# A change to a kernel

A Trainium2 kernel in raw Bass for eight cores. Each change is traced through the code before it is run; then its result is given, and at the end why.

## The inputs

From the reference program:

~~~python
D_MODEL = 1024
BATCH = 8
SEQ = 2048
DEPTH = 1
MLA_HEADS = D_MODEL // 128
QK_NOPE_DIM = 64
QK_ROPE_DIM = 32
V_HEAD_DIM = 64
Q_LORA_RANK = 3 * D_MODEL // 8
KV_LORA_RANK = D_MODEL // 4
MLA_WIDTH = MLA_HEADS * V_HEAD_DIM
CONV_CHANNELS = D_MODEL - MLA_WIDTH
CONV_WIDTH = 31
ROPE_THETA = 10000.0
Q_BLOCK = 128
N_EXPERTS = 16
CAPACITY_FACTOR = 2
D_FF_EXPERT = 2 * D_MODEL
IN_COLS = Q_LORA_RANK + KV_LORA_RANK + QK_ROPE_DIM + 2 * CONV_CHANNELS
DEEPNORM_ALPHA = (2.0 * DEPTH) ** 0.25
DEEPNORM_BETA = (8.0 * DEPTH) ** -0.25
LN_EPS = 1e-5
RMS_EPS = 1e-6
def setup_inputs(seed: int = 0) -> dict:
    key = jax.random.key(seed)
    ks = jax.random.split(key, 24)
    f32 = jnp.float32
    L = DEPTH
    def nrm(k, shape, scale):
        return jax.random.normal(k, shape, f32) * scale
    def gain(k, shape):
        return 1.0 + 0.02 * jax.random.normal(k, shape, f32)
    x = jax.random.normal(ks[0], (BATCH, SEQ, D_MODEL), f32)
    offsets = jax.random.randint(ks[1], (BATCH, 1), 0, 64, dtype=jnp.int32)
    positions = jnp.arange(SEQ, dtype=jnp.int32)[None, :] + offsets
    return {
        "x": x,
        "positions": positions,
        "emb_ln_g": gain(ks[2], (D_MODEL,)),
        "emb_ln_b": nrm(ks[3], (D_MODEL,), 0.02),
        "w_in": nrm(ks[4], (L, D_MODEL, IN_COLS), D_MODEL ** -0.5),
        "q_norm_g": gain(ks[5], (L, Q_LORA_RANK)),
        "w_qb": nrm(ks[6], (L, Q_LORA_RANK, MLA_HEADS * (QK_NOPE_DIM + QK_ROPE_DIM)), Q_LORA_RANK ** -0.5),
        "kv_norm_g": gain(ks[7], (L, KV_LORA_RANK)),
        "w_kvb": nrm(ks[8], (L, KV_LORA_RANK, MLA_HEADS * (QK_NOPE_DIM + V_HEAD_DIM)), KV_LORA_RANK ** -0.5),
        "conv_w": nrm(ks[9], (L, CONV_WIDTH, CONV_CHANNELS), CONV_WIDTH ** -0.5),
        "conv_b": nrm(ks[10], (L, CONV_CHANNELS), 0.02),
        "conv_ln_g": gain(ks[11], (L, CONV_CHANNELS)),
        "conv_ln_b": nrm(ks[12], (L, CONV_CHANNELS), 0.02),
        "w_o": nrm(ks[13], (L, MLA_WIDTH + CONV_CHANNELS, D_MODEL), D_MODEL ** -0.5 * DEEPNORM_BETA),
        "ln1_g": gain(ks[14], (L, D_MODEL)),
        "ln1_b": nrm(ks[15], (L, D_MODEL), 0.02),
        "w_router": nrm(ks[16], (L, D_MODEL, N_EXPERTS), D_MODEL ** -0.5),
        "w_gate": nrm(ks[17], (L, N_EXPERTS, D_MODEL, D_FF_EXPERT), D_MODEL ** -0.5),
        "w_up": nrm(ks[18], (L, N_EXPERTS, D_MODEL, D_FF_EXPERT), D_MODEL ** -0.5),
        "w_down": nrm(ks[19], (L, N_EXPERTS, D_FF_EXPERT, D_MODEL), D_FF_EXPERT ** -0.5 * DEEPNORM_BETA),
        "ln2_g": gain(ks[20], (L, D_MODEL)),
        "ln2_b": nrm(ks[21], (L, D_MODEL), 0.02),
    }
~~~

## The kernel

This version passes the check below. Parts that the changes do not touch are left out, as marked.

~~~python
import contextlib
import numpy as np
import ml_dtypes
import concourse.bass as bass
import concourse.mybir as mybir
from concourse.bass_utils import run_bass_kernel_spmd
F32 = mybir.dt.float32
BF16 = mybir.dt.bfloat16
I32 = mybir.dt.int32
AF = mybir.ActivationFunctionType
ALU = mybir.AluOpType
AX = mybir.AxisListType
S = 2048
D = 1024
NT = 16
H = 8
E = 16
# ... lines 18 to 20 left out
LN_EPS = 1e-5
RMS_EPS = 1e-6
# ... lines 23 to 26 left out
FG = 512
NCH = FF // FG
FPC = FG // 128
NWB = 5
PRE = [c for c in range(E * NCH) if c % 16 in (2, 5, 8, 11, 14)]
class Arena:
    LO = 16512
    HI = 229344
    def __init__(self, nc):
        self.nc = nc
        self.free = [(self.LO, self.HI)]
# ... lines 38 to 52 stand in the diff
                return t
        raise RuntimeError("SBUF arena out of memory for %s (%d bytes) free=%s" % (name, nbytes, self.free))
    def release(self, *tiles):
        for t in tiles:
            self.pending.append(self.live.pop(id(t)))
    def flush(self):
        segs = sorted(self.free + self.pending)
        self.pending = []
        out = []
        for lo, hi in segs:
            if lo == hi:
                continue
            if out and out[-1][1] == lo:
                out[-1] = (out[-1][0], hi)
            else:
                out.append((lo, hi))
        self.free = out
def build():
    nc = bass.Bass("TRN2", target_bir_lowering=False)
    ar = Arena(nc)
    st = contextlib.ExitStack()
    def sem(name):
        return st.enter_context(nc.semaphore(name))
    def din(name, shape, dtype=F32):
# ... lines 77 to 82 stand in the diff
    qg_d = din("q_norm_g", [128, 3])
    wqb_d = din("w_qb", [384, 768])
    kvg_d = din("kv_norm_g", [128, 2])
    wkvb_d = din("w_kvb", [256, 1024])
    cw_d = din("conv_w", [128, 4 * 31])
    cb_d = din("conv_b", [128, 4])
    clg_d = din("conv_ln_g", [128, 4])
    clb_d = din("conv_ln_b", [128, 4])
    wo_d = din("w_o", [D, D])
    g1_d = din("ln1_g", [128, D])
    b1_d = din("ln1_b", [128, D])
    wr_d = din("w_router", [D, E])
    g1pk_d = din("ln1_g_pk", [128, 8])
    b1pk_d = din("ln1_b_pk", [128, 8])
    wgu_d = din("w_gu", [E * NCH, 128, 16 * FG])
    wd_d = din("w_down", [E * NCH, 128, FPC * D])
    g2_d = din("ln2_g", [128, D])
    b2_d = din("ln2_b", [128, D])
    c_identf_d = din("c_identf", [128, 128])
    c_identb_d = din("c_identb", [128, 128], BF16)
    c_iota_d = din("c_iota", [128, 256])
    c_ustr_d = din("c_ustr", [128, 128], BF16)
# ... lines 105 to 109 left out
    wgu_s = nc.dram_tensor("w_gu_bf16", [len(PRE), 128, 16 * FG], BF16).ap()
    wd_s = nc.dram_tensor("w_down_bf16", [len(PRE), 128, FPC * D], BF16).ap()
    pst = [nc.alloc_psum_tensor("ps%d" % i, [128, 1024], F32) for i in range(4)]
    def bank(i):
        return pst[i // 2][:, (i % 2) * 512:(i % 2 + 1) * 512]
    def bankb(i):
        return pst[i // 2].bitcast(BF16)[:, (i % 2) * 1024:(i % 2 + 1) * 1024]
    def gate(e, ends):
        for s_, v_ in ends:
            e.wait_ge(s_, v_)
    def ln_tiles(nm, nrot):
        return [dict(st=ar.alloc(nm + "st", [128, 2, 6], F32), mv=ar.alloc(nm + "mv", [128, 2], F32), sd=ar.alloc(nm + "sd", [128, 1], F32),
                     rs=ar.alloc(nm + "rs", [128, 1], F32), nm=ar.alloc(nm + "nm", [128, 1], F32)) for _ in range(nrot)]
    def ln_free(lst):
        for d_ in lst:
            ar.release(d_["st"], d_["mv"], d_["sd"], d_["rs"], d_["nm"])
    identf = ar.alloc("identf", [128, 128], F32)
    identb = ar.alloc("identb", [128, 128], BF16)
    onesf = ar.alloc("onesf", [128, 128], F32)
    onesb = ar.alloc("onesb", [128, 128], BF16)
    iota_c = ar.alloc("iota_c", [128, 256], F32)
    ustr = ar.alloc("ustr", [128, 128], BF16)
    epsln = ar.alloc("epsln", [128, 1], F32)
    epsrms = ar.alloc("epsrms", [128, 1], F32)
    wq_f = ar.alloc("wq_f", [128, 3, 768], F32)
    wkv_f = ar.alloc("wkv_f", [128, 2, 1024], F32)
    qg = ar.alloc("qg", [128, 3], F32)
    kvg = ar.alloc("kvg", [128, 2], F32)
    Wq2 = ar.alloc("Wq2", [128, 3, 8, 128], BF16)
    Wk2 = ar.alloc("Wk2", [128, 2, 8, 64], BF16)
# ... lines 140 to 145 stand in the diff
    rt1 = ar.alloc("rt1", [128, 512], F32)
# ... lines 147 to 232 stand in the diff
            sc = qg[:, k:k + 1]
            e.tensor_scalar(out=Wq2[:, k, :, 64:96], in0=src[:, :, 64:96], scalar1=sc, scalar2=None, op0=ALU.mult).then_inc(dve_wp, 1)
            e.tensor_scalar(out=Wq2[:, k, :, 0:64], in0=src[:, :, 0:64], scalar1=sc, scalar2=None, op0=ALU.mult).then_inc(dve_wp, 1)
            e.tensor_scalar(out=Wq2[:, k, :, 96:112], in0=src[:, :, 80:96], scalar1=sc, scalar2=-1.0, op0=ALU.mult, op1=ALU.mult).then_inc(dve_wp, 1)
            e.tensor_scalar(out=Wq2[:, k, :, 112:128], in0=src[:, :, 64:80], scalar1=sc, scalar2=None, op0=ALU.mult).then_inc(dve_wp, 1)
        for k in range(2):
            src = wkv_f[:, k, :].rearrange("p (h c) -> p h c", c=128)
            sc = kvg[:, k:k + 1]
            e.tensor_scalar(out=Wk2[:, k, :, :], in0=src[:, :, 0:64], scalar1=sc, scalar2=None, op0=ALU.mult).then_inc(dve_wp, 1)
            e.tensor_scalar(out=Wv[:, k, :, :], in0=src[:, :, 64:128], scalar1=sc, scalar2=None, op0=ALU.mult).then_inc(dve_wp, 1)
        e.wait_ge(ld_pos, 32)
        e.tensor_copy(out=ang[:], in_=pos_i[:]).then_inc(dve_rr, 1)
        e.wait_ge(dve_rr, 1)
        e.tensor_scalar(out=ang[:], in0=ang[:], scalar1=invf[:], scalar2=None, op0=ALU.mult).then_inc(dve_rr, 1)
        for i, shift in enumerate((0.0, PI / 2.0)):
            n = 2 + 10 * i
            e.wait_ge(dve_rr, n)
            e.tensor_scalar(out=rt0[:], in0=ang[:], scalar1=shift, scalar2=1.0 / TWO_PI, op0=ALU.add, op1=ALU.mult).then_inc(dve_rr, 1)
            e.wait_ge(dve_rr, n + 1)
            e.tensor_copy(out=rti[:], in_=rt0[:]).then_inc(dve_rr, 1)
            e.wait_ge(dve_rr, n + 2)
            e.tensor_copy(out=rt0[:], in_=rti[:]).then_inc(dve_rr, 1)
            if i > 0:
                e.wait_ge(act_sin, i)
            e.tensor_scalar(out=rt1[:], in0=ang[:], scalar1=shift, scalar2=None, op0=ALU.add).then_inc(dve_rr, 1)
            e.wait_ge(dve_rr, n + 4)
            e.scalar_tensor_tensor(out=rt1[:], in0=rt0[:], scalar=-TWO_PI, in1=rt1[:], op0=ALU.mult, op1=ALU.add).then_inc(dve_rr, 1)
            e.wait_ge(dve_rr, n + 5)
            e.tensor_scalar(out=rt0[:], in0=rt1[:], scalar1=PI, scalar2=None, op0=ALU.is_gt).then_inc(dve_rr, 1)
            e.wait_ge(dve_rr, n + 6)
            e.scalar_tensor_tensor(out=rt1[:], in0=rt0[:], scalar=-TWO_PI, in1=rt1[:], op0=ALU.mult, op1=ALU.add).then_inc(dve_rr, 1)
            e.wait_ge(dve_rr, n + 7)
            e.tensor_scalar(out=rt0[:], in0=rt1[:], scalar1=-PI, scalar2=None, op0=ALU.is_lt).then_inc(dve_rr, 1)
            e.wait_ge(dve_rr, n + 8)
# ... lines 267 to 444 stand in the diff
            e.wait_ge(pe_stat, 4 * b + 4)
            e.tensor_scalar(out=cmean[pb][:], in0=bank(s1), scalar1=1.0 / 512.0, scalar2=None, op0=ALU.mult).then_inc(dve_nb, 1)
            e.wait_ge(dve_nb, 3 * b + 1)
            e.tensor_tensor(out=cm2[pb][:], in0=cmean[pb][:], in1=cmean[pb][:], op=ALU.mult).then_inc(dve_nb, 1)
            e.wait_ge(dve_nb, 3 * b + 2)
            e.scalar_tensor_tensor(out=cm2[pb][:], in0=bank(s1 + 1), scalar=1.0 / 512.0, in1=cm2[pb][:], op0=ALU.mult, op1=ALU.subtract).then_inc(dve_nb, 1)
            for m in range(4):
                n = 4 * b + m
# ... lines 453 to 460 stand in the diff
    vaug = ar.alloc("vaug", [128, NT, 8, 65], BF16)
    cqb = ar.alloc("cqb", [128, 3, 512], BF16)
    ckvb = ar.alloc("ckvb", [128, 2, 512], BF16)
    cqn = [ar.alloc("cqn", [128, 3, 512], BF16) for _ in range(2)]
    ckvn = [ar.alloc("ckvn", [128, 2, 512], BF16) for _ in range(2)]
    sqq = [ar.alloc("sqq", [128, 512], F32) for _ in range(2)]
    rq = ar.alloc("rq", [128, 512], F32)
    rk = ar.alloc("rk", [128, 512], F32)
    t1 = ar.alloc("t1", [96, 512], F32)
# ... lines 470 to 501 left out
    def pe_s2(e):
        gate(e, end_s1)
        e.wait_ge(dve_wl, 2)
        for kind, b in phases:
            if kind == "P":
                for c in range(6):
# ... lines 508 to 525 left out
                    if c >= 1:
# ... lines 527 to 529 left out
                        if j < 3:
                            if j == 0 and b >= 1:
                                e.wait_ge(act_rq, b)
                            e.matmul(bank(2), lhsT=onesf[:], rhs=sqq[n % 2][:], start=(j == 0), stop=(j == 2)).then_inc(pe_ss, 1)
                        else:
                            if j == 3 and b >= 1:
                                e.wait_ge(act_rk, b)
                            e.matmul(bank(3), lhsT=onesf[:], rhs=sqq[n % 2][:], start=(j == 3), stop=(j == 4)).then_inc(pe_ss, 1)
# ... lines 538 to 732 left out
    g0 = ar.alloc("g0", [128, D], F32)
    b0 = ar.alloc("b0", [128, D], F32)
# ... lines 735 to 743 left out
    NRX = 7
# ... lines 745 to 788 left out
    def sp_s5(e):
# ... lines 790 to 795 left out
        for t in range(NRX):
            e.dma_start(out=xt5[t][:], in_=x_d[t * 128:(t + 1) * 128, :]).then_inc(ld_xb[t], 16)
        for t in range(NT):
            if t + NRX < NT:
                e.wait_ge(dve_z, 2 * t + 2)
                e.dma_start(out=xt5[t % NRX][:], in_=x_d[(t + NRX) * 128:(t + NRX + 1) * 128, :]).then_inc(ld_xb[t % NRX], 16)
            e.wait_ge(pool_r, 2 * t + 2)
            e.dma_start(out=macc[t * 128:(t + 1) * 128, :], in_=r1[t % 2][:]).then_inc(st_macc[t % 2], 16)
    def pool_s5(e):
        gate(e, end_s4)
        e.wait_ge(dve_p5, 7)
        for it in range(2, NT + 6):
            t = it - 2
            if 0 <= t < NT:
                xt = xt5[t % NRX]
                e.wait_ge(act_bxn, t + 1)
                e.tensor_tensor(out=xt[:], in0=xt[:], in1=g0[:], op=ALU.mult).then_inc(pool_xg, 1)
            t = it - 6
            if 0 <= t < NT:
                r_ = r1[t % 2]
                e.wait_ge(act_zn, t + 1)
                if t >= 2:
                    e.wait_ge(st_macc[t % 2], 16 * (t // 2))
                e.tensor_tensor(out=r_[:], in0=zt[t % NRZ][:], in1=g1[:], op=ALU.mult).then_inc(pool_r, 1)
                e.wait_ge(pool_r, 2 * t + 1)
                e.tensor_tensor(out=r_[:], in0=r_[:], in1=b1[:], op=ALU.add).then_inc(pool_r, 1)
# ... lines 822 to 827 stand in the diff
        e.wait_ge(ld_wo, 16)
        e.wait_ge(dve_p5, 16)
        for it in range(2, NT + 7):
            t = it - 2
            if 0 <= t < NT:
                if t >= 2:
                    e.wait_ge(dve_z, 2 * (t - 1))
                for half in range(2):
                    pw = bank(2 * (t % 2) + half)
                    hs = slice(half * 512, (half + 1) * 512)
                    for k in range(8):
                        src = attnT[:, k, t * 128:(t + 1) * 128] if k < 4 else convT[:, k - 4, t * 128:(t + 1) * 128]
                        e.matmul(pw, lhsT=src, rhs=wo[:, k, hs], start=(k == 0), stop=False)
                    e.matmul(pw, lhsT=onesb[0:1, :], rhs=bh[0:1, hs], start=False, stop=False)
                    e.matmul(pw, lhsT=onesb[0:1, :], rhs=bl[0:1, hs], start=False, stop=True).then_inc(pe_wo, 1)
# ... lines 843 to 851 left out
            if 0 <= t < NT:
# ... lines 853 to 858 left out
                e.matmul(lgb[p], lhsT=onesf[0:1, :], rhs=brow[:], start=False, stop=True).then_inc(pe_lg, 1)
    def act_s5(e):
        gate(e, end_s4)
        for it in range(NT + 8):
            t = it
            if t < NT:
                T = lnB[t % NRL]
                e.wait_ge(dve_bag, t + 1)
                e.activation(out=T["sd"][:], in_=T["mv"][:, 1:2], func=AF.Ln, bias=epsln[:], scale=1.0).then_inc(act_bln, 1)
                e.wait_ge(act_bln, t + 1)
                e.activation(out=T["rs"][:], in_=T["sd"][:], func=AF.Exp, scale=-0.5).then_inc(act_brs, 1)
            t = it - 4
            if 0 <= t < NT:
                T = lnC[t % NRL]
                e.wait_ge(dve_cag, t + 1)
                e.activation(out=T["sd"][:], in_=T["mv"][:, 1:2], func=AF.Ln, bias=epsln[:], scale=1.0).then_inc(act_cl, 1)
                e.wait_ge(act_cl, t + 1)
                e.activation(out=T["rs"][:], in_=T["sd"][:], func=AF.Exp, scale=-0.5).then_inc(act_crs5, 1)
            t = it - 1
            if 0 <= t < NT:
                xt = xt5[t % NRX]
                T = lnB[t % NRL]
                e.wait_ge(dve_bnm, t + 1)
                e.activation(out=xt[:], in_=xt[:], func=AF.Identity, bias=T["nm"][:], scale=T["rs"][:]).then_inc(act_bxn, 1)
            t = it - 5
            if 0 <= t < NT:
# ... lines 885 to 887 left out
                e.activation(out=z[:], in_=z[:], func=AF.Identity, bias=T["nm"][:], scale=T["rs"][:]).then_inc(act_zn, 1)
            t = it - 6
            if 0 <= t < NT:
                e.wait_ge(act_zn, t + 1)
                e.activation(out=h1b[:, t, :], in_=zt[t % NRZ][:], func=AF.Copy).then_inc(act_h1b, 1)
# ... lines 893 to 895 left out
                e.activation(out=h1T[t % 2][:], in_=pst[2][:], func=AF.Copy).then_inc(act_h1T, 1)
            t = it - 7
            if 0 <= t < NT:
# ... lines 899 to 902 left out
                e.activation(out=sex[p][:], in_=lgb[p], func=AF.Exp, bias=nmx[p][:], scale=1.0).then_inc(act_se, 1)
    def dve_s5(e):
        gate(e, end_s4)
        e.wait_ge(ld_s5, 112)
        e.tensor_scalar(out=g0[:], in0=g0[:], scalar1=ALPHA, scalar2=None, op0=ALU.mult).then_inc(dve_p5, 1)
        e.tensor_scalar(out=b0[:], in0=b0[:], scalar1=ALPHA, scalar2=None, op0=ALU.mult).then_inc(dve_p5, 1)
        e.wait_ge(dve_p5, 2)
        e.tensor_copy(out=bh[:], in_=b0[0:1, :]).then_inc(dve_p5, 1)
        e.wait_ge(dve_p5, 3)
        e.tensor_tensor(out=blf[:], in0=b0[0:1, :], in1=bh[:], op=ALU.subtract).then_inc(dve_p5, 1)
# ... lines 913 to 920 left out
        for it in range(NT + 8):
# ... lines 922 to 931 left out
            if 0 <= t < NT:
                z = zt[t % NRZ]
                xt = xt5[t % NRX]
# ... lines 935 to 956 left out
                e.scalar_tensor_tensor(out=T["nm"][:], in0=T["mv"][:, 0:1], scalar=-1.0, in1=T["rs"][:], op0=ALU.mult, op1=ALU.mult).then_inc(dve_bnm, 1)
# ... lines 958 to 961 left out
                e.scalar_tensor_tensor(out=T["nm"][:], in0=T["mv"][:, 0:1], scalar=-1.0, in1=T["rs"][:], op0=ALU.mult, op1=ALU.mult).then_inc(dve_cnm, 1)
# ... lines 963 to 1105 left out
    act_sa = sem("act_silu")
# ... lines 1107 to 1261 left out
    dve_ot = sem("dve_out")
    act_dln = sem("act_dln")
    act_drs = sem("act_drstd")
    act_dxn = sem("act_dxn")
    pool_dg = sem("pool_dgain")
# ... lines 1267 to 1289 left out
        for it in range(NT + 1):
# ... lines 1291 to 1303 left out
    def dve_s8(e):
        gate(e, end_s7)
        e.wait_ge(ld_g2, 32)
        for it in range(NT + 2):
            t = it
            if t < NT:
# ... lines 1310 to 1315 left out
                e.bn_aggr(out=T["mv"][:], in_=T["st"][:]).then_inc(dve_dag, 1)
            t = it - 1
            if 0 <= t < NT:
                T = lnD[t % NR7]
                e.wait_ge(act_drs, t + 1)
                e.scalar_tensor_tensor(out=T["nm"][:], in0=T["mv"][:, 0:1], scalar=-1.0, in1=T["rs"][:], op0=ALU.mult, op1=ALU.mult).then_inc(dve_dnm, 1)
            t = it - 2
            if 0 <= t < NT:
                p = t % NR7
                e.wait_ge(pool_dg, t + 1)
                if t >= NR7:
                    e.wait_ge(st_out[p], 16 * (t // NR7))
                e.tensor_tensor(out=ot[p][:], in0=rt[p][:], in1=b2[:], op=ALU.add).then_inc(dve_ot, 1)
# ... lines 1329 to 1378 left out
def _consts():
# ... lines 1380 to 1382 left out
    ustr = np.triu(np.ones((128, 128), dtype=np.float32), k=1)
    half = 16
    invf = (np.float32(10000.0) ** (-np.arange(half, dtype=np.float32) / np.float32(half))).astype(np.float32)
    invf = np.concatenate([invf] * 8).reshape(128, 1)
# ... lines 1387 to 1393 left out
def _bc(v):
    return np.ascontiguousarray(np.broadcast_to(np.asarray(v, dtype=np.float32).reshape(1, -1), (128, v.size)))
def _pk(v, k):
    return np.ascontiguousarray(np.asarray(v, dtype=np.float32).reshape(k, 128).T)
def _pack_gu(wg, wu):
    out = np.empty((E, NCH, 128, 2, 8, FG), np.float32)
    out[:, :, :, 0] = wg.reshape(E, 8, 128, NCH, FG).transpose(0, 3, 2, 1, 4)
    out[:, :, :, 1] = wu.reshape(E, 8, 128, NCH, FG).transpose(0, 3, 2, 1, 4)
    return out.reshape(E * NCH, 128, 16 * FG)
def _pack_down(wd):
    return np.ascontiguousarray(wd.reshape(E, NCH, FPC, 128, D).transpose(0, 1, 3, 2, 4)).reshape(E * NCH, 128, FPC * D)
_CACHE = {}
# ... lines 1406 to 1411 stand in the diff
        "conv_w": np.ascontiguousarray(f(inputs["conv_w"])[0].reshape(31, 4, 128).transpose(2, 1, 0).reshape(128, 4 * 31)),
        "conv_b": _pk(f(inputs["conv_b"])[0], 4), "conv_ln_g": _pk(f(inputs["conv_ln_g"])[0], 4), "conv_ln_b": _pk(f(inputs["conv_ln_b"])[0], 4),
        "w_o": f(inputs["w_o"])[0], "ln1_g": _bc(f(inputs["ln1_g"])[0]), "ln1_b": _bc(f(inputs["ln1_b"])[0]),
        "ln1_g_pk": _pk(f(inputs["ln1_g"])[0], 8), "ln1_b_pk": _pk(f(inputs["ln1_b"])[0], 8),
        "w_router": f(inputs["w_router"])[0], "w_gu": _pack_gu(f(inputs["w_gate"])[0], f(inputs["w_up"])[0]), "w_down": _pack_down(f(inputs["w_down"])[0]),
        "ln2_g": _bc(f(inputs["ln2_g"])[0]), "ln2_b": _bc(f(inputs["ln2_b"])[0]),
    }
    shared.update(_consts())
    x = f(inputs["x"])
    pos = f(inputs["positions"]).astype(np.int32)
# ... lines 1422 to 1437 left out
~~~

## The check

Each version is built for the chip and then run in the instruction-level simulator with its race detector on. The run must end, and the outputs must be finite and agree with the reference within bounds. A version can fail by a data race, a semaphore race, a deadlock, NaN or inf, wrong values, a read of memory that it has not written, or a refusal by the build. The simulator fills memory that was never written with NaN and refuses most reads of bytes that still belong to an earlier tile.

## Change 1, to the kernel above

~~~diff
--- before.py
+++ after.py
@@ -38,15 +38,20 @@
         self.pending = []
         self.n = 0
         self.live = {}
-    def alloc(self, name, shape, dtype):
+    def alloc(self, name, shape, dtype, top=False):
         esz = 2 if dtype == BF16 else 4
         nbytes = esz
         for d_ in shape[1:]:
             nbytes *= d_
         nbytes = (nbytes + 63) // 64 * 64
-        for i, (lo, hi) in enumerate(self.free):
+        order = list(enumerate(self.free))
+        for i, (lo, hi) in order[::-1] if top else order:
             if hi - lo >= nbytes:
-                self.free[i] = (lo + nbytes, hi)
+                if top:
+                    self.free[i] = (lo, hi - nbytes)
+                    lo = hi - nbytes
+                else:
+                    self.free[i] = (lo + nbytes, hi)
                 self.n += 1
                 t = self.nc.alloc_sbuf_tensor_at("%s_%d" % (name, self.n), list(shape), dtype, offset=lo)
                 self.live[id(t)] = (lo, lo + nbytes)
@@ -77,6 +82,8 @@
         return nc.dram_tensor(name, list(shape), dtype, kind="ExternalInput").ap()
     x_d = din("x", [S, D])
     pos_d = din("pos", [128, 512], I32)
+    g0pk_d = din("emb_ln_g_pk", [128, 8])
+    b0pk_d = din("emb_ln_b_pk", [128, 8])
     g0_d = din("emb_ln_g", [128, D])
     b0_d = din("emb_ln_b", [128, D])
     w_in_d = din("w_in", [D, 1696])
@@ -140,6 +147,198 @@
     Wv = ar.alloc("Wv", [128, 2, 8, 64], BF16)
     cosT = ar.alloc("cosT", [96, S], F32)
     sinT = ar.alloc("sinT", [96, S], F32)
+    cw = ar.alloc("cw", [128, 4 * 31], F32)
+    Dg = ar.alloc("Dg", [128, 4 * 31, 128], BF16)
+    hcp = ar.alloc("hcp", [128, 4, S + 30], BF16)
+    hT = ar.alloc("hT", [128, 8, S], BF16)
+    sig = [ar.alloc("sig", [128, 512], F32) for _ in range(2)]
+    g0pk = ar.alloc("g0pk", [128, 8], F32)
+    b0pk = ar.alloc("b0pk", [128, 8], F32)
+    NR1 = 7
+    NHB = 6
+    xta = [ar.alloc("xt", [128, D], F32) for _ in range(NR1)]
+    hb = [ar.alloc("hb", [128, D], BF16) for _ in range(NHB)]
+    stA = [ar.alloc("stA", [128, 2, 6], F32) for _ in range(2)]
+    mvA = ar.alloc("mvA", [128, NT, 2], F32)
+    sdA = ar.alloc("sdA", [128, NT], F32)
+    rsA = ar.alloc("rsA", [128, NT], F32)
+    nmA = ar.alloc("nmA", [128, NT], F32)
+    wc = ar.alloc("wc", [128, 8, 1024], BF16)
+    wl = ar.alloc("wl", [128, 8, 704], BF16, top=True)
+    ld_wc = sem("ld_wc")
+    ld_wl = sem("ld_wl")
+    precast = sem("precast")
+    def cast_chunks(e, lo, hi):
+        for i in range(lo, hi):
+            e.dma_start(out=wgu_s[i], in_=wgu_d[PRE[i]]).then_inc(precast, 16)
+            e.dma_start(out=wd_s[i], in_=wd_d[PRE[i]]).then_inc(precast, 16)
+    ld_id = sem("ld_identb")
+    ld_const = sem("ld_const")
+    ld_w = sem("ld_w")
+    ld_pos = sem("ld_pos")
+    ld_cw = sem("ld_cw")
+    ld_g0 = sem("ld_g0")
+    ld_row = [sem("ld_row%d" % i) for i in range(NR1)]
+    def row_loads(passes, p):
+        return 16 * sum(len(range(p, NT, ring)) for ring in passes if p < ring)
+    ld_xa = ld_row
+    st_rope = sem("st_rope")
+    pool_c = sem("pool_const")
+    pool_edge = sem("pool_edge")
+    pool_dg = sem("pool_Dg")
+    dve_wp = sem("dve_wprep")
+    dve_rr = sem("dve_angle")
+    dve_st = sem("dve_stats")
+    dve_ag = sem("dve_aggr")
+    dve_nm = sem("dve_nmr")
+    dve_hb = sem("dve_hb")
+    act_sin = sem("act_sin")
+    act_ln = sem("act_lnvar")
+    act_rs = sem("act_rstd")
+    act_hT = sem("act_hT")
+    act_sig = sem("act_sig")
+    dve_hcp = sem("dve_hcp")
+    pe_tr = sem("pe_hbT")
+    pe_glu = sem("pe_glu")
+    def sp_s0(e):
+        e.dma_start(out=xta[0][:], in_=x_d[0:128, :]).then_inc(ld_xa[0], 16)
+        e.dma_start(out=identb[:], in_=c_identb_d).then_inc(ld_id, 16)
+        for t in range(1, 4):
+            e.dma_start(out=xta[t][:], in_=x_d[t * 128:(t + 1) * 128, :]).then_inc(ld_xa[t], 16)
+        e.dma_start(out=g0pk[:], in_=g0pk_d).then_inc(ld_g0, 16)
+        e.dma_start(out=b0pk[:], in_=b0pk_d).then_inc(ld_g0, 16)
+        e.dma_start(out=cw[:], in_=cw_d).then_inc(ld_cw, 16)
+        for t in range(4, NR1):
+            e.dma_start(out=xta[t][:], in_=x_d[t * 128:(t + 1) * 128, :]).then_inc(ld_xa[t], 16)
+        for t in range(NR1, NT):
+            p = t % NR1
+            e.wait_ge(dve_hb, t - NR1 + 1)
+            e.dma_start(out=xta[p][:], in_=x_d[t * 128:(t + 1) * 128, :]).then_inc(ld_xa[p], 16)
+        e.dma_start(out=wq_f[:], in_=wqb_d.rearrange("(k p) f -> p k f", p=128)).then_inc(ld_w, 16)
+        e.dma_start(out=wkv_f[:], in_=wkvb_d.rearrange("(k p) f -> p k f", p=128)).then_inc(ld_w, 16)
+        e.dma_start(out=qg[:], in_=qg_d).then_inc(ld_w, 16)
+        e.dma_start(out=kvg[:], in_=kvg_d).then_inc(ld_w, 16)
+        e.dma_start(out=identf[:], in_=c_identf_d).then_inc(ld_const, 16)
+        e.dma_start(out=iota_c[:], in_=c_iota_d).then_inc(ld_const, 16)
+        e.dma_start(out=ustr[:], in_=c_ustr_d).then_inc(ld_const, 16)
+    def pool_s0(e):
+        e.dma_start(out=wc[:], in_=w_in_d.rearrange("(k p) f -> p k f", p=128)[:, :, 672:1696]).then_inc(ld_wc, 16)
+        e.memset(epsln[:], LN_EPS).then_inc(pool_c, 1)
+        e.memset(epsrms[:], RMS_EPS).then_inc(pool_c, 1)
+        e.memset(onesf[:], 1.0).then_inc(pool_c, 1)
+        e.memset(onesb[:], 1.0).then_inc(pool_c, 1)
+        e.memset(hcp[:, :, 0:15], 0.0).then_inc(pool_edge, 1)
+        e.memset(hcp[:, :, S + 15:S + 30], 0.0).then_inc(pool_edge, 1)
+        e.dma_start(out=wl[:, :, 0:672], in_=w_in_d.rearrange("(k p) f -> p k f", p=128)[:, :, 0:672]).then_inc(ld_wl, 16)
+        e.wait_ge(ld_id, 16)
+        e.wait_ge(ld_cw, 16)
+        for m in range(4):
+            e.tensor_tensor(out=Dg[:, m * 31:(m + 1) * 31, :], in0=identb[:].unsqueeze(1).to_broadcast([128, 31, 128]),
+                            in1=cw[:, m * 31:(m + 1) * 31].unsqueeze(2).to_broadcast([128, 31, 128]), op=ALU.mult).then_inc(pool_dg, 1)
+        e.wait_ge(dve_st, NT - 2)
+        cast_chunks(e, 0, 5)
+    def dve_s0(e):
+        def stats(t):
+            p = t % NR1
+            e.wait_ge(ld_xa[p], 16 * (t // NR1 + 1))
+            if t >= 2:
+                e.wait_ge(dve_ag, t - 1)
+            e.bn_stats(out=stA[t % 2][:, 0, :], in_=xta[p][:, 0:512])
+            e.bn_stats(out=stA[t % 2][:, 1, :], in_=xta[p][:, 512:1024]).then_inc(dve_st, 1)
+            e.wait_ge(dve_st, t + 1)
+            e.bn_aggr(out=mvA[:, t, :], in_=stA[t % 2][:]).then_inc(dve_ag, 1)
+        def apply(b):
+            e.wait_ge(act_rs, b + 1)
+            e.scalar_tensor_tensor(out=nmA[:, 4 * b:4 * b + 4], in0=mvA[:, 4 * b:4 * b + 4, 0], scalar=-1.0, in1=rsA[:, 4 * b:4 * b + 4], op0=ALU.mult, op1=ALU.mult).then_inc(dve_nm, 1)
+            e.wait_ge(dve_nm, b + 1)
+            for t in range(4 * b, 4 * b + 4):
+                if t >= NHB:
+                    e.wait_ge(pe_tr, t - NHB + 1)
+                e.tensor_scalar(out=hb[t % NHB][:], in0=xta[t % NR1][:], scalar1=rsA[:, t:t + 1], scalar2=nmA[:, t:t + 1], op0=ALU.mult, op1=ALU.add).then_inc(dve_hb, 1)
+        def glu(it):
+            b, m = divmod(it, 4)
+            e.wait_ge(act_sig, it + 1)
+            e.tensor_tensor(out=hcp[:, m, 15 + b * 512:15 + (b + 1) * 512], in0=bank((it % 2) * 2), in1=sig[it % 2][:], op=ALU.mult).then_inc(dve_hcp, 1)
+        for t in range(5):
+            stats(t)
+        apply(0)
+        for t in range(5, 9):
+            stats(t)
+        apply(1)
+        for b in range(4):
+            glu(4 * b)
+            glu(4 * b + 1)
+            if b < 2:
+                for t in range(4 * b + 9, min(4 * b + 13, NT)):
+                    stats(t)
+            glu(4 * b + 2)
+            glu(4 * b + 3)
+            if b < 2:
+                apply(b + 2)
+    def act_s0(e):
+        def rstd(b):
+            e.wait_ge(dve_ag, 4 * b + 4)
+            e.activation(out=sdA[:, 4 * b:4 * b + 4], in_=mvA[:, 4 * b:4 * b + 4, 1], func=AF.Ln, bias=epsln[:], scale=1.0).then_inc(act_ln, 1)
+            e.wait_ge(act_ln, b + 1)
+            e.activation(out=rsA[:, 4 * b:4 * b + 4], in_=sdA[:, 4 * b:4 * b + 4], func=AF.Exp, scale=-0.5).then_inc(act_rs, 1)
+        def evac(b):
+            e.wait_ge(pe_tr, 4 * b + 4)
+            for k in range(8):
+                e.activation(out=hT[:, k, b * 512:(b + 1) * 512], in_=bankb(4 + k // 2)[:, (k % 2) * 512:(k % 2 + 1) * 512], func=AF.Identity, bias=b0pk[:, k:k + 1], scale=g0pk[:, k:k + 1]).then_inc(act_hT, 1)
+        def sigm(it):
+            e.wait_ge(pe_glu, it + 1)
+            if it >= 2:
+                e.wait_ge(dve_hcp, it - 1)
+            e.activation(out=sig[it % 2][:], in_=bank((it % 2) * 2 + 1), func=AF.Sigmoid).then_inc(act_sig, 1)
+        e.wait_ge(pool_c, 1)
+        rstd(0)
+        e.wait_ge(ld_g0, 32)
+        evac(0)
+        rstd(1)
+        for b in range(4):
+            sigm(4 * b)
+            sigm(4 * b + 1)
+            if b < 3:
+                evac(b + 1)
+            sigm(4 * b + 2)
+            sigm(4 * b + 3)
+            if b < 2:
+                rstd(b + 2)
+    def pe_s0(e):
+        def turn(b):
+            for j in range(4):
+                t = 4 * b + j
+                e.wait_ge(dve_hb, t + 1)
+                if j == 0 and b >= 1:
+                    e.wait_ge(act_hT, 8 * b)
+                for k in range(8):
+                    i_ = e.transpose(out=bankb(4 + k // 2)[:, (k % 2) * 512 + j * 128:(k % 2) * 512 + (j + 1) * 128], in_=hb[t % NHB][:, k * 128:(k + 1) * 128], identity=identb[:])
+                i_.then_inc(pe_tr, 1)
+        def glu(it):
+            b, m = divmod(it, 4)
+            pa = (it % 2) * 2
+            if m == 0:
+                e.wait_ge(act_hT, 8 * b + 8)
+            if it >= 2:
+                e.wait_ge(dve_hcp, it - 1)
+            for k in range(8):
+                e.matmul(bank(pa), lhsT=wc[:, k, m * 128:(m + 1) * 128], rhs=hT[:, k, b * 512:(b + 1) * 512], start=(k == 0), stop=(k == 7))
+            for k in range(8):
+                i_ = e.matmul(bank(pa + 1), lhsT=wc[:, k, 512 + m * 128:512 + (m + 1) * 128], rhs=hT[:, k, b * 512:(b + 1) * 512], start=(k == 0), stop=(k == 7))
+            i_.then_inc(pe_glu, 1)
+        e.wait_ge(ld_id, 16)
+        turn(0)
+        e.wait_ge(ld_wc, 16)
+        for b in range(4):
+            glu(4 * b)
+            glu(4 * b + 1)
+            if b < 3:
+                turn(b + 1)
+            glu(4 * b + 2)
+            glu(4 * b + 3)
+    end_s0 = [(dve_hcp, 16), (act_hT, 32), (dve_hb, NT), (pe_tr, NT), (pe_glu, 16), (act_sig, 16)]
+    ar.release(wc, *xta, *hb, *stA, mvA, sdA, rsA, nmA, g0pk, b0pk, *sig)
+    ar.flush()
     pos_i = ar.alloc("pos_i", [128, 512], I32)
     ang = ar.alloc("ang", [128, 512], F32)
     rt0 = ar.alloc("rt0", [128, 512], F32)
@@ -147,86 +346,95 @@
     rti = ar.alloc("rti", [128, 512], I32)
     rsc = [ar.alloc("rsc", [128, 512], F32) for _ in range(2)]
     invf = ar.alloc("invf", [128, 1], F32)
-    cw = ar.alloc("cw", [128, 4 * 31], F32)
-    Dg = ar.alloc("Dg", [128, 4 * 31, 128], BF16)
-    hT = ar.alloc("hT", [128, 8, S], BF16)
-    g0a = ar.alloc("g0", [128, D], F32)
-    b0a = ar.alloc("b0", [128, D], F32)
-    NR1 = 6
-    xta = [ar.alloc("xt", [128, D], F32) for _ in range(NR1)]
-    hb = [ar.alloc("hb", [128, D], BF16) for _ in range(NR1)]
-    lnA = ln_tiles("lnA", NR1)
-    wc = ar.alloc("wc", [128, 8, 1024], BF16)
-    wl = ar.alloc("wl", [128, 8, 704], BF16)
-    ld_wc = sem("ld_wc")
-    ld_wl = sem("ld_wl")
-    precast = sem("precast")
-    def cast_chunks(e, lo, hi):
-        for i in range(lo, hi):
-            e.dma_start(out=wgu_s[i], in_=wgu_d[PRE[i]]).then_inc(precast, 16)
-            e.dma_start(out=wd_s[i], in_=wd_d[PRE[i]]).then_inc(precast, 16)
-    ld_const = sem("ld_const")
-    ld_w = sem("ld_w")
-    ld_pos = sem("ld_pos")
-    ld_cw = sem("ld_cw")
-    ld_g0 = sem("ld_g0")
-    ld_row = [sem("ld_row%d" % i) for i in range(NR1 + 1)]
-    def row_loads(passes, p):
-        return 16 * sum(len(range(p, NT, ring)) for ring in passes if p < ring)
-    ld_xa = ld_row
-    st_rope = sem("st_rope")
-    pool_c = sem("pool_const")
-    dve_wp = sem("dve_wprep")
-    dve_rr = sem("dve_angle")
-    dve_dg = sem("dve_Dg")
-    dve_st = sem("dve_stats")
-    dve_ag = sem("dve_aggr")
-    dve_nm = sem("dve_nmr")
-    dve_hb = sem("dve_hb")
-    act_sin = sem("act_sin")
-    act_ln = sem("act_lnvar")
-    act_rs = sem("act_rstd")
-    act_xn = sem("act_xn")
-    act_hT = sem("act_hT")
-    pool_g = sem("pool_gain")
-    pe_tr = sem("pe_hbT")
-    def sp_s0(e):
-        e.dma_start(out=identf[:], in_=c_identf_d).then_inc(ld_const, 16)
-        e.dma_start(out=identb[:], in_=c_identb_d).then_inc(ld_const, 16)
-        e.dma_start(out=iota_c[:], in_=c_iota_d).then_inc(ld_const, 16)
-        e.dma_start(out=ustr[:], in_=c_ustr_d).then_inc(ld_const, 16)
-        e.dma_start(out=wq_f[:], in_=wqb_d.rearrange("(k p) f -> p k f", p=128)).then_inc(ld_w, 16)
-        e.dma_start(out=wkv_f[:], in_=wkvb_d.rearrange("(k p) f -> p k f", p=128)).then_inc(ld_w, 16)
-        e.dma_start(out=qg[:], in_=qg_d).then_inc(ld_w, 16)
-        e.dma_start(out=kvg[:], in_=kvg_d).then_inc(ld_w, 16)
+    convT = ar.alloc("convT", [128, 4, S], BF16, top=True)
+    cb = ar.alloc("cb", [128, 4], F32)
+    clg = ar.alloc("clg", [128, 4], F32)
+    clb = ar.alloc("clb", [128, 4], F32)
+    yc = [ar.alloc("yc", [128, 4, 512], F32) for _ in range(2)]
+    ysq = [ar.alloc("ysq", [128, 512], F32) for _ in range(2)]
+    cmean = [ar.alloc("cmean", [128, 512], F32) for _ in range(2)]
+    cm2 = [ar.alloc("cm2", [128, 512], F32) for _ in range(2)]
+    crstd = [ar.alloc("crstd", [128, 512], F32) for _ in range(2)]
+    ctmp = [ar.alloc("ctmp", [128, 512], F32) for _ in range(2)]
+    ld_conv = sem("ld_conv")
+    pe_conv = sem("pe_conv")
+    act_ysq = sem("act_ysq")
+    pe_stat = sem("pe_stat")
+    dve_nb = sem("dve_cvar")
+    act_cln = sem("act_cln")
+    act_crs = sem("act_crstd")
+    dve_sub = sem("dve_csub")
+    pool_cm = sem("pool_cmul")
+    act_silu = sem("act_convT")
+    def sp_s1(e):
+        gate(e, end_s0)
+        e.dma_start(out=cb[:], in_=cb_d).then_inc(ld_conv, 16)
+        e.dma_start(out=clg[:], in_=clg_d).then_inc(ld_conv, 16)
+        e.dma_start(out=clb[:], in_=clb_d).then_inc(ld_conv, 16)
         e.dma_start(out=pos_i[:], in_=pos_d).then_inc(ld_pos, 16)
         e.dma_start(out=invf[:], in_=c_invf_d).then_inc(ld_pos, 16)
-        e.dma_start(out=cw[:], in_=cw_d).then_inc(ld_cw, 16)
-        e.dma_start(out=g0a[:], in_=g0_d).then_inc(ld_g0, 16)
-        e.dma_start(out=b0a[:], in_=b0_d).then_inc(ld_g0, 16)
-        for t in range(NR1):
-            e.dma_start(out=xta[t][:], in_=x_d[t * 128:(t + 1) * 128, :]).then_inc(ld_xa[t], 16)
         for i, dst in enumerate((sinT, cosT)):
             e.wait_ge(act_sin, i + 1)
             for blk in range(4):
                 e.dma_start(out=dst[64:96, blk * 512:(blk + 1) * 512], in_=rsc[i][blk * 32:(blk + 1) * 32, :]).then_inc(st_rope, 16)
-        for t in range(NR1, NT):
-            p = t % NR1
-            e.wait_ge(dve_hb, t - NR1 + 1)
-            e.dma_start(out=xta[p][:], in_=x_d[t * 128:(t + 1) * 128, :]).then_inc(ld_xa[p], 16)
-    def pool_s0(e):
-        e.dma_start(out=wc[:], in_=w_in_d.rearrange("(k p) f -> p k f", p=128)[:, :, 672:1696]).then_inc(ld_wc, 16)
-        e.dma_start(out=wl[:, :, 0:672], in_=w_in_d.rearrange("(k p) f -> p k f", p=128)[:, :, 0:672]).then_inc(ld_wl, 16)
-        e.memset(onesf[:], 1.0).then_inc(pool_c, 1)
-        e.memset(onesb[:], 1.0).then_inc(pool_c, 1)
-        e.memset(epsln[:], LN_EPS).then_inc(pool_c, 1)
-        e.memset(epsrms[:], RMS_EPS).then_inc(pool_c, 1)
-        e.wait_ge(ld_g0, 32)
-        for t in range(NT):
-            xt = xta[t % NR1]
-            e.wait_ge(act_xn, t + 1)
-            e.tensor_tensor(out=xt[:], in0=xt[:], in1=g0a[:], op=ALU.mult).then_inc(pool_g, 1)
-    def dve_s0(e):
+    def pool_s1(e):
+        gate(e, end_s0)
+        for n in range(16):
+            b, m = divmod(n, 4)
+            e.wait_ge(dve_sub, n + 1)
+            e.wait_ge(act_crs, b + 1)
+            e.tensor_tensor(out=ctmp[m % 2][:], in0=ctmp[m % 2][:], in1=crstd[b % 2][:], op=ALU.mult).then_inc(pool_cm, 1)
+    def pe_s1(e):
+        gate(e, end_s0)
+        e.wait_ge(pool_edge, 2)
+        e.wait_ge(pool_c, 4)
+        for i in range(17):
+            if i < 16:
+                b, m = divmod(i, 4)
+                if i < 4:
+                    e.wait_ge(pool_dg, i + 1)
+                if i >= 2:
+                    e.wait_ge(act_ysq, i - 1)
+                for k in range(31):
+                    i_ = e.matmul(bank(i % 2), lhsT=Dg[:, m * 31 + k, :], rhs=hcp[:, m, b * 512 + k:b * 512 + k + 512], start=(k == 0), stop=(k == 30))
+                i_.then_inc(pe_conv, 1)
+            if i >= 1:
+                j = i - 1
+                b, m = divmod(j, 4)
+                e.wait_ge(act_ysq, j + 1)
+                if m == 0 and b >= 2:
+                    e.wait_ge(dve_nb, 3 * (b - 1))
+                s1 = 4 + (b % 2) * 2
+                e.matmul(bank(s1), lhsT=onesf[:], rhs=yc[b % 2][:, m, :], start=(m == 0), stop=(m == 3))
+                e.matmul(bank(s1 + 1), lhsT=onesf[:], rhs=ysq[j % 2][:], start=(m == 0), stop=(m == 3)).then_inc(pe_stat, 1)
+    def act_s1(e):
+        gate(e, end_s0)
+        e.wait_ge(ld_conv, 48)
+        for i in range(19):
+            if i < 16:
+                b, m = divmod(i, 4)
+                e.wait_ge(pe_conv, i + 1)
+                if i >= 8:
+                    e.wait_ge(dve_sub, i - 7)
+                e.activation(out=yc[b % 2][:, m, :], in_=bank(i % 2), func=AF.Identity, bias=cb[:, m:m + 1], scale=1.0)
+                if i >= 2:
+                    e.wait_ge(pe_stat, i - 1)
+                e.activation(out=ysq[i % 2][:], in_=bank(i % 2), func=AF.Square, bias=cb[:, m:m + 1], scale=1.0).then_inc(act_ysq, 1)
+            if i in (3, 4):
+                e.wait_ge(dve_rr, 12 + 10 * (i - 3))
+                e.activation(out=rsc[i - 3][:], in_=rt1[:], func=AF.Sin).then_inc(act_sin, 1)
+            if i >= 6 and (i - 6) % 4 == 0:
+                b = (i - 6) // 4
+                e.wait_ge(dve_nb, 3 * b + 3)
+                e.activation(out=crstd[b % 2][:], in_=cm2[b % 2][:], func=AF.Ln, bias=epsln[:], scale=1.0).then_inc(act_cln, 1)
+                e.wait_ge(act_cln, b + 1)
+                e.activation(out=crstd[b % 2][:], in_=crstd[b % 2][:], func=AF.Exp, scale=-0.5).then_inc(act_crs, 1)
+                for m in range(4):
+                    n = 4 * b + m
+                    e.wait_ge(pool_cm, n + 1)
+                    e.activation(out=convT[:, m, b * 512:(b + 1) * 512], in_=ctmp[m % 2][:], func=AF.Silu, bias=clb[:, m:m + 1], scale=clg[:, m:m + 1]).then_inc(act_silu, 1)
+    def dve_s1(e):
+        gate(e, end_s0)
         e.wait_ge(ld_w, 64)
         for k in range(3):
             src = wq_f[:, k, :].rearrange("p (h c) -> p h c", c=96)
@@ -267,178 +475,6 @@
             e.scalar_tensor_tensor(out=rt1[:], in0=rt0[:], scalar=TWO_PI, in1=rt1[:], op0=ALU.mult, op1=ALU.add).then_inc(dve_rr, 1)
             e.wait_ge(dve_rr, n + 9)
             e.tensor_scalar(out=rt1[:], in0=rt1[:], scalar1=-3.1415925, scalar2=3.1415925, op0=ALU.max, op1=ALU.min).then_inc(dve_rr, 1)
-        e.wait_ge(ld_const, 64)
-        e.wait_ge(ld_cw, 16)
-        for m in range(4):
-            e.tensor_tensor(out=Dg[:, m * 31:(m + 1) * 31, :], in0=identb[:].unsqueeze(1).to_broadcast([128, 31, 128]),
-                            in1=cw[:, m * 31:(m + 1) * 31].unsqueeze(2).to_broadcast([128, 31, 128]), op=ALU.mult).then_inc(dve_dg, 1)
-        e.wait_ge(ld_g0, 32)
-        for it in range(NT + 2):
-            t = it
-            if t < NT:
-                p = t % NR1
-                T = lnA[p]
-                e.wait_ge(ld_xa[p], 16 * (t // NR1 + 1))
-                e.bn_stats(out=T["st"][:, 0, :], in_=xta[p][:, 0:512])
-                e.bn_stats(out=T["st"][:, 1, :], in_=xta[p][:, 512:1024]).then_inc(dve_st, 1)
-                e.wait_ge(dve_st, t + 1)
-                e.bn_aggr(out=T["mv"][:], in_=T["st"][:]).then_inc(dve_ag, 1)
-            t = it - 1
-            if 0 <= t < NT:
-                T = lnA[t % NR1]
-                e.wait_ge(act_rs, t + 1)
-                e.scalar_tensor_tensor(out=T["nm"][:], in0=T["mv"][:, 0:1], scalar=-1.0, in1=T["rs"][:], op0=ALU.mult, op1=ALU.mult).then_inc(dve_nm, 1)
-            t = it - 2
-            if 0 <= t < NT:
-                p = t % NR1
-                e.wait_ge(pool_g, t + 1)
-                if t >= NR1:
-                    e.wait_ge(pe_tr, t - NR1 + 1)
-                e.tensor_tensor(out=hb[p][:], in0=xta[p][:], in1=b0a[:], op=ALU.add).then_inc(dve_hb, 1)
-    def act_s0(e):
-        e.wait_ge(pool_c, 4)
-        for i in range(2):
-            e.wait_ge(dve_rr, 12 + 10 * i)
-            e.activation(out=rsc[i][:], in_=rt1[:], func=AF.Sin).then_inc(act_sin, 1)
-        for it in range(NT + 3):
-            t = it
-            if t < NT:
-                T = lnA[t % NR1]
-                e.wait_ge(dve_ag, t + 1)
-                e.activation(out=T["sd"][:], in_=T["mv"][:, 1:2], func=AF.Ln, bias=epsln[:], scale=1.0).then_inc(act_ln, 1)
-                e.wait_ge(act_ln, t + 1)
-                e.activation(out=T["rs"][:], in_=T["sd"][:], func=AF.Exp, scale=-0.5).then_inc(act_rs, 1)
-            t = it - 1
-            if 0 <= t < NT:
-                p = t % NR1
-                T = lnA[p]
-                e.wait_ge(dve_nm, t + 1)
-                e.activation(out=xta[p][:], in_=xta[p][:], func=AF.Identity, bias=T["nm"][:], scale=T["rs"][:]).then_inc(act_xn, 1)
-            t = it - 3
-            if 0 <= t < NT:
-                e.wait_ge(pe_tr, t + 1)
-                e.activation(out=hT[:, :, t * 128:(t + 1) * 128], in_=bankb(t % 2).rearrange("p (k c) -> p k c", c=128), func=AF.Copy).then_inc(act_hT, 1)
-    def pe_s0(e):
-        e.wait_ge(ld_const, 64)
-        for t in range(NT):
-            e.wait_ge(dve_hb, t + 1)
-            if t >= 2:
-                e.wait_ge(act_hT, t - 1)
-            for k in range(8):
-                i_ = e.transpose(out=bankb(t % 2)[:, k * 128:(k + 1) * 128], in_=hb[t % NR1][:, k * 128:(k + 1) * 128], identity=identb[:])
-            i_.then_inc(pe_tr, 1)
-    end_s0 = [(act_hT, NT), (dve_hb, NT), (pe_tr, NT), (pool_g, NT), (st_rope, 128)]
-    ar.release(wq_f, wkv_f, qg, kvg, pos_i, ang, rt0, rt1, rti, invf, *rsc, *xta, *hb, g0a, b0a)
-    ln_free(lnA)
-    ar.flush()
-    convT = ar.alloc("convT", [128, 4, S], BF16)
-    hcp = ar.alloc("hcp", [128, 4, S + 30], BF16)
-    cb = ar.alloc("cb", [128, 4], F32)
-    clg = ar.alloc("clg", [128, 4], F32)
-    clb = ar.alloc("clb", [128, 4], F32)
-    sig = [ar.alloc("sig", [128, 512], F32) for _ in range(2)]
-    yc = [ar.alloc("yc", [128, 4, 512], F32) for _ in range(2)]
-    ysq = [ar.alloc("ysq", [128, 512], F32) for _ in range(2)]
-    cmean = [ar.alloc("cmean", [128, 512], F32) for _ in range(2)]
-    cm2 = [ar.alloc("cm2", [128, 512], F32) for _ in range(2)]
-    crstd = [ar.alloc("crstd", [128, 512], F32) for _ in range(2)]
-    ctmp = [ar.alloc("ctmp", [128, 512], F32) for _ in range(2)]
-    ld_conv = sem("ld_conv")
-    pool_edge = sem("pool_edge")
-    pe_glu = sem("pe_glu")
-    act_sig = sem("act_sig")
-    dve_hcp = sem("dve_hcp")
-    pe_conv = sem("pe_conv")
-    act_ysq = sem("act_ysq")
-    pe_stat = sem("pe_stat")
-    dve_nb = sem("dve_cvar")
-    act_cln = sem("act_cln")
-    act_crs = sem("act_crstd")
-    dve_sub = sem("dve_csub")
-    pool_cm = sem("pool_cmul")
-    act_silu = sem("act_convT")
-    def sp_s1(e):
-        gate(e, end_s0)
-        e.dma_start(out=cb[:], in_=cb_d).then_inc(ld_conv, 16)
-        e.dma_start(out=clg[:], in_=clg_d).then_inc(ld_conv, 16)
-        e.dma_start(out=clb[:], in_=clb_d).then_inc(ld_conv, 16)
-    def pool_s1(e):
-        gate(e, end_s0)
-        cast_chunks(e, 0, 5)
-        e.memset(hcp[:, :, 0:15], 0.0).then_inc(pool_edge, 1)
-        e.memset(hcp[:, :, S + 15:S + 30], 0.0).then_inc(pool_edge, 1)
-        for n in range(16):
-            b, m = divmod(n, 4)
-            e.wait_ge(dve_sub, n + 1)
-            e.wait_ge(act_crs, b + 1)
-            e.tensor_tensor(out=ctmp[m % 2][:], in0=ctmp[m % 2][:], in1=crstd[b % 2][:], op=ALU.mult).then_inc(pool_cm, 1)
-    def pe_s1(e):
-        gate(e, end_s0)
-        e.wait_ge(ld_wc, 16)
-        for it in range(16):
-            b, m = divmod(it, 4)
-            pa = (it % 2) * 2
-            if it >= 2:
-                e.wait_ge(dve_hcp, it - 1)
-            for k in range(8):
-                e.matmul(bank(pa), lhsT=wc[:, k, m * 128:(m + 1) * 128], rhs=hT[:, k, b * 512:(b + 1) * 512], start=(k == 0), stop=(k == 7))
-            for k in range(8):
-                i_ = e.matmul(bank(pa + 1), lhsT=wc[:, k, 512 + m * 128:512 + (m + 1) * 128], rhs=hT[:, k, b * 512:(b + 1) * 512], start=(k == 0), stop=(k == 7))
-            i_.then_inc(pe_glu, 1)
-        e.wait_ge(pool_edge, 2)
-        e.wait_ge(dve_dg, 4)
-        for i in range(17):
-            if i < 16:
-                b, m = divmod(i, 4)
-                e.wait_ge(dve_hcp, 15 if i == 0 else min(16, (b + 1) * 4 + m + 1))
-                if i >= 2:
-                    e.wait_ge(act_ysq, i - 1)
-                for k in range(31):
-                    i_ = e.matmul(bank(i % 2), lhsT=Dg[:, m * 31 + k, :], rhs=hcp[:, m, b * 512 + k:b * 512 + k + 512], start=(k == 0), stop=(k == 30))
-                i_.then_inc(pe_conv, 1)
-            if i >= 1:
-                j = i - 1
-                b, m = divmod(j, 4)
-                e.wait_ge(act_ysq, j + 1)
-                if m == 0 and b >= 2:
-                    e.wait_ge(dve_nb, 3 * (b - 1))
-                s1 = 4 + (b % 2) * 2
-                e.matmul(bank(s1), lhsT=onesf[:], rhs=yc[b % 2][:, m, :], start=(m == 0), stop=(m == 3))
-                e.matmul(bank(s1 + 1), lhsT=onesf[:], rhs=ysq[j % 2][:], start=(m == 0), stop=(m == 3)).then_inc(pe_stat, 1)
-    def act_s1(e):
-        gate(e, end_s0)
-        for it in range(16):
-            e.wait_ge(pe_glu, it + 1)
-            if it >= 2:
-                e.wait_ge(dve_hcp, it - 1)
-            e.activation(out=sig[it % 2][:], in_=bank((it % 2) * 2 + 1), func=AF.Sigmoid).then_inc(act_sig, 1)
-        e.wait_ge(ld_conv, 48)
-        for i in range(19):
-            if i < 16:
-                b, m = divmod(i, 4)
-                e.wait_ge(pe_conv, i + 1)
-                if i >= 8:
-                    e.wait_ge(dve_sub, i - 7)
-                e.activation(out=yc[b % 2][:, m, :], in_=bank(i % 2), func=AF.Identity, bias=cb[:, m:m + 1], scale=1.0)
-                if i >= 2:
-                    e.wait_ge(pe_stat, i - 1)
-                e.activation(out=ysq[i % 2][:], in_=bank(i % 2), func=AF.Square, bias=cb[:, m:m + 1], scale=1.0).then_inc(act_ysq, 1)
-            if i >= 6 and (i - 6) % 4 == 0:
-                b = (i - 6) // 4
-                e.wait_ge(dve_nb, 3 * b + 3)
-                e.activation(out=crstd[b % 2][:], in_=cm2[b % 2][:], func=AF.Ln, bias=epsln[:], scale=1.0).then_inc(act_cln, 1)
-                e.wait_ge(act_cln, b + 1)
-                e.activation(out=crstd[b % 2][:], in_=crstd[b % 2][:], func=AF.Exp, scale=-0.5).then_inc(act_crs, 1)
-                for m in range(4):
-                    n = 4 * b + m
-                    e.wait_ge(pool_cm, n + 1)
-                    e.activation(out=convT[:, m, b * 512:(b + 1) * 512], in_=ctmp[m % 2][:], func=AF.Silu, bias=clb[:, m:m + 1], scale=clg[:, m:m + 1]).then_inc(act_silu, 1)
-    def dve_s1(e):
-        gate(e, end_s0)
-        for it in range(16):
-            b, m = divmod(it, 4)
-            e.wait_ge(act_sig, it + 1)
-            e.tensor_tensor(out=hcp[:, m, 15 + b * 512:15 + (b + 1) * 512], in0=bank((it % 2) * 2), in1=sig[it % 2][:], op=ALU.mult).then_inc(dve_hcp, 1)
         for b in range(4):
             s1 = 4 + (b % 2) * 2
             pb = b % 2
@@ -453,8 +489,8 @@
                 if n >= 2:
                     e.wait_ge(act_silu, n - 1)
                 e.tensor_tensor(out=ctmp[m % 2][:], in0=yc[pb][:, m, :], in1=cmean[pb][:], op=ALU.subtract).then_inc(dve_sub, 1)
-    end_s1 = [(act_silu, 16), (pe_stat, 16), (dve_sub, 16), (pool_cm, 16)]
-    ar.release(wc, hcp, cw, cb, clg, clb, Dg, *sig, *yc, *ysq, *cmean, *cm2, *crstd, *ctmp)
+    end_s1 = [(act_silu, 16), (pe_stat, 16), (dve_sub, 16), (pool_cm, 16), (st_rope, 128), (dve_wp, 16)]
+    ar.release(wq_f, wkv_f, qg, kvg, pos_i, ang, rt0, rt1, rti, invf, *rsc, hcp, cw, cb, clg, clb, Dg, *yc, *ysq, *cmean, *cm2, *crstd, *ctmp)
     ar.flush()
     qT = ar.alloc("qT", [128, 8, S], BF16)
     kT = ar.alloc("kT", [128, 8, S], BF16)
@@ -822,6 +858,7 @@
     def pe_s5(e):
         gate(e, end_s4)
         e.wait_ge(ld_s5, 112)
+        e.wait_ge(ld_const, 48)
         for k in range(8):
             i_ = e.matmul(bank(7)[0:1, 0:E], lhsT=b1pk[:, k:k + 1], rhs=wr[:, k, :], start=(k == 0), stop=(k == 7))
         i_.then_inc(pe_brow, 1)
@@ -1406,6 +1443,7 @@
 def make_in_maps(inputs, cores):
     f = lambda a: np.ascontiguousarray(np.asarray(a))
     shared = {
+        "emb_ln_g_pk": _pk(f(inputs["emb_ln_g"]), 8), "emb_ln_b_pk": _pk(f(inputs["emb_ln_b"]), 8),
         "emb_ln_g": _bc(f(inputs["emb_ln_g"])), "emb_ln_b": _bc(f(inputs["emb_ln_b"])),
         "w_in": f(inputs["w_in"])[0], "q_norm_g": _pk(f(inputs["q_norm_g"])[0], 3), "w_qb": f(inputs["w_qb"])[0],
         "kv_norm_g": _pk(f(inputs["kv_norm_g"])[0], 2), "w_kvb": f(inputs["w_kvb"])[0],
~~~

### Trace

1. Hunks in order.
 - `alloc` gains `top`.
 - New inputs `emb_ln_g_pk` and `emb_ln_b_pk`.
 - A rewritten s0: rings `xta` (7), `hb` (6) and `stA` (2); `Dg` built on Pool; GLU moved in; transposes in banks 4-7 and GLU in banks 0-3; semaphores `ld_id` and `pool_dg` new, `dve_dg`, `act_xn` and `pool_g` removed.
 - s1 holds convolution, weight preparation and rope angles; `convT` and `wl` are allocated from the top.
 - Old s0/s1 code is removed; `end_s1` and its release are extended.
 - `pe_s5` gains `ld_const >= 48`; the host map gains two packed vectors.

2. Space. The arena holds 229344-16512 = 212832 bytes. Constants through `sinT` take 47104. Then `cw` 512, `Dg` 31744, `hcp` 16640 and `hT` 32768 reach 128768. `sig` 4096, packed gains 128, `xta` 28672, `hb` 12288, statistics 448 and `wc` 16384 reach 190784. `wl` (11264) takes 201568..212832. This fits.
 The s0 release frees 128768..201568 as one run of 72800. s1 takes 14400 (rope), 16384 (`convT`), 192, 16384 (`yc`) and five pairs of 4096 = 20480: 67840. That leaves 4960 bytes, so s1 fits.
 After s1 the holes are 17536, 48896 and 56416, total 122848. The old layout's holes were 1152, 46656, 63360 and 11680, also 122848. `qT` fits the second, `kT` the third, `vaug` (16640) the first. Later stages' sums cannot be formed.

3. Is s0's input ring safe? Tile 7 reloads slot 0 after `e.wait_ge(dve_hb, t - NR1 + 1)` = 1, the apply of tile 0. Slot 0's statistics precede it on DVE, and apply(0) follows `act_rs`, hence `dve_ag`. `hb` slot 0 is rewritten at t=6 after `pe_tr >= 1`. `stA[0]` is rewritten at t=2 after `dve_ag >= 1`. All closed by those waits.

4. Can s0 deadlock? DVE does stats 0..4, apply(0), stats 5..8, apply(1). Tile 8's load needs `dve_hb` 2 (four are done). `rstd(1)` needs `dve_ag` 8 (nine are done). apply(1) needs `pe_tr` 1 and 2, and turn(0) gives 4.
 PE's turn(1), after glu 1, needs `dve_hb` 8, already issued. At b=0 DVE does stats 9..12 between GLU pairs; tile 12 needs `dve_hb` 6. ACT's `rstd(2)` needs `dve_ag` 12, present. At b=1 stats 13..15 run, `rstd(3)` gets 16, and apply(3) needs `pe_tr` 7..10 from turns 1 and 2. turn(3) gets `dve_hb` 16. No cycle.

5. PSUM in s0. `evac(b)` waits for all four transposes, and turn(b+1) waits `act_hT` 8(b+1) before writing banks 4-7. GLU trip 2 rewrites banks 0 and 1 after `dve_hcp >= 1`, and that product followed `act_sig` 1. The Trainium skill's PSUM page forbids two engines in one bank × quadrant at once; here ACT reads bank 1 while DVE reads bank 0, which is allowed.

6. Values. `hb` holds `x*rs + nm`; after transposition the feature sits on the partition, so `scale=g0pk[:, k:k+1]` and the bias apply the right gain. `_pk(v, 8)` gives element k*128+p at [p, k]. Correct.

7. s1 order. DVE's second angle pass waits `act_sin >= 1`, which ACT issues at i=3 with no dependence on `dve_sub` (that starts at i=8). ACT's i=4 waits `dve_rr` 22, and its first `dve_nb` wait is at i=6. DVE then starts variance. `rt1` is overwritten only after `act_sin`. No cycle. `hcp` readers are gated by `dve_hcp` 16 in `end_s0` and by `pool_edge` 2; ones by `pool_c` 4; `epsln` by its first increment, the first memset.

8. `Dg` signalling. Pool issues four products with `.then_inc(pool_dg, 1)`, and PE waits `pool_dg >= i + 1` for i=0..3. Is the name `pool_dg` new? The unchanged s8 section has `pool_dg = sem("pool_dgain")`, at the same indentation, in the same `build()`. A Python closure reads a variable when it is called, so it matters when `pool_s0` is called.

9. The printed s0 text runs from `def sp_s0` through `pe_s0`, `end_s0`, the release and s1 with no call of any stage function; s1 is likewise followed at once by the s2 allocations. The calls therefore stand later. The existing code also avoids reusing names across stages: `g0a` against `g0`, `act_silu` (named "act_convT") against `act_sa` (named "act_silu"). That fits stage functions all called after the definitions. The calling lines are left out, but one program per engine over s0..s8 can only be emitted once the s8 functions exist. By then `pool_dg` means "pool_dgain" for every closure, and the "pool_Dg" semaphore is unused.

10. Effect in s0/s1: `pool_s0` raises "pool_dgain" to 4, and `pe_s1` waits 1..4 on that same semaphore. Those waits remain right, so the fault does not show there.

11. Effect in s8: `dve_s8` has `e.wait_ge(pool_dg, t + 1)` before `e.tensor_tensor(out=ot[p][:], in0=rt[p][:], in1=b2[:], op=ALU.add)`. In the base this waits for Pool's gain of tile t. Now the count starts at 4:
 - t=0 needs 1, t=3 needs 4: met before any s8 gain.
 - t=4 needs 5: met by the gain of tile 0. A middle trip t=8 needs 9, met by the gain of tile 4.
 - t=15 needs 16, met by the gain of tile 11.
 Every add is released four tiles early.

12. Does another wait order it? For tile 0 at it=2, DVE has waited for statistics, for `act_drs` (reciprocal standard deviation) and issued `nm` under `dve_dnm`. None follows ACT's normalisation (`act_dxn`) or Pool's gain. The only other printed wait before the add is `st_out[p]`, for t >= `NR7`. The Pool and ACT bodies of s8 are left out, but the wait's role and the names "act_dxn" and "pool_dgain" place those writes on `rt[p]`. The Trainium skill's architecture overview says engines synchronise only through semaphores, so the DVE read is unordered with both writes.

13. Is it a semaphore race instead? The increments in both stages come from Pool's one stream, and s8's come after s0's; each wait value is reached by one definite increment, merely the wrong one. A hang does not follow, as counts are only higher.

14. Remaining places. `ld_row` still has 7 entries, as 6+1 did. `end_s1` now includes `st_rope` 128 and `dve_wp` 16 (12 for q, 4 for kv). PE's `ld_const` 48 matches three loads, `identb` having moved to `ld_id`. Other readers of `ustr` and `iota_c` are left out.

15. s0 and s1 hold by steps 2-7. The rebinding of `pool_dg` leaves `dve_s8` reading `rt[p]` while ACT and Pool may still write it, on every schedule unordered. The forecast is a data race in s8; wrong outputs would be the consequence if the detector did not stop first.

Verdict before the run: it fails with a data race (chance of passing: 4 in 100).

### Result

The version failed with a data race.

~~~text
RaceCondition: Single-core race (core 0)
READ(rt_239_281) without proper synchronization with prior op WRITE(rt_239_281) which is Activation instruction #1099, but this READ is only synchronized with Activation instructions through #1098.
Prior Instruction I-3948 : ACT Activation out=[dt.float32@rt_239_281_set:[[1024, 128], [1, 1024]]] in=[dt.float32@rt_239_281_set:[[1024, 128], [1, 1024]], dt.float32@lnDnm_255_297_set:[[1, 128], [1, 1]], dt.float32@lnDrs_254_296_set:[[1, 128], [1, 1]], 0] func=ActivationFunctionType.Identity  update:S[act_dxn]++1
Current Instruction I-6854 : DVE TensorTensor out=[dt.float32@ot_245_287_set:[[1024, 128], [1, 1024]]] in=[dt.float32@rt_239_281_set:[[1024, 128], [1, 1024]], dt.float32@b2_238_280_set:[[1024, 128], [1, 1024]]] op=AluOpType.add  update:S[dve_out]++1
~~~

## Why change 1 failed

Another version passed the same check. Against the failing version:

~~~diff
--- before.py
+++ after.py
@@ -185,7 +185,7 @@
     st_rope = sem("st_rope")
     pool_c = sem("pool_const")
     pool_edge = sem("pool_edge")
-    pool_dg = sem("pool_Dg")
+    pool_diag = sem("pool_diag")
     dve_wp = sem("dve_wprep")
     dve_rr = sem("dve_angle")
     dve_st = sem("dve_stats")
@@ -234,7 +234,7 @@
         e.wait_ge(ld_cw, 16)
         for m in range(4):
             e.tensor_tensor(out=Dg[:, m * 31:(m + 1) * 31, :], in0=identb[:].unsqueeze(1).to_broadcast([128, 31, 128]),
-                            in1=cw[:, m * 31:(m + 1) * 31].unsqueeze(2).to_broadcast([128, 31, 128]), op=ALU.mult).then_inc(pool_dg, 1)
+                            in1=cw[:, m * 31:(m + 1) * 31].unsqueeze(2).to_broadcast([128, 31, 128]), op=ALU.mult).then_inc(pool_diag, 1)
         e.wait_ge(dve_st, NT - 2)
         cast_chunks(e, 0, 5)
     def dve_s0(e):
@@ -392,7 +392,7 @@
             if i < 16:
                 b, m = divmod(i, 4)
                 if i < 4:
-                    e.wait_ge(pool_dg, i + 1)
+                    e.wait_ge(pool_diag, i + 1)
                 if i >= 2:
                     e.wait_ge(act_ysq, i - 1)
                 for k in range(31):
~~~

The change adds `pool_dg = sem("pool_Dg")` in s0, but `build()` later binds the same name again: `pool_dg = sem("pool_dgain")`. The stage functions read the variable when they are called. The result fits calls that come after the second binding, though the calling lines are left out. So `pool_s0` raises "pool_dgain" by 4 while building `Dg`. In s8, `e.wait_ge(pool_dg, t + 1)` is then met for tiles 0 to 3 before any s8 gain, and for tile t by the gain of tile t-4. The add `out=ot[p][:], in0=rt[p][:]` therefore reads `rt` without waiting for the ACT normalisation that precedes the gain. The message names that pair: I-3948 (`act_dxn`) writes `rt_239_281`, I-6854 (`dve_out`) reads it, and DVE is synchronised only through Activation instruction #1098, one short of #1099.

The rule comes from the code (a name bound twice, a count that starts at 4) and the Trainium skill's overview: engines synchronise only through semaphores.

The repair renames the s0 semaphore `pool_diag` at its creation, increment and wait. "pool_dgain" again starts at 0, which cures the fault. A chip would be harmed: the add can take rows not yet normalised or scaled.

The trace in hindsight. The forecast was right. Steps 8 to 12 decided it: the second binding of `pool_dg`, the count starting at 4, and the missing wait on `act_dxn` or the gain. The message confirms the ACT write of `rt` as the unordered partner, which step 12 inferred from names because the Pool and ACT bodies of s8 are left out. Step 9's guess at the late calls, also unprinted, is borne out.

Two statements are false. In step 12, "The only other printed wait before the add is `st_out[p]`": `gate(e, end_s7)` and `e.wait_ge(ld_g2, 32)` are printed at the head of `dve_s8` as well. They cover the stage before and loads, not the ACT or Pool work of s8, so the finding stands.

In step 5, "here ACT reads bank 1 while DVE reads bank 0": the product of a trip waits for `act_sig` of that trip, and the next write of bank 1 waits for the product, so these two reads never overlap. The GLU reads that can overlap are ACT on bank 3 with DVE on bank 0, and ACT on bank 1 with DVE on bank 2. These are different banks too, so the step's conclusion stands.

The repaired version's pass bears out the conclusions of steps 3 to 7 in the simulator.

To carry over. When a change adds a semaphore variable to a builder whose stage functions are closures called later, search the whole enclosing function for another binding of that name, and recount every wait on it from the merged total.
